# A change to a kernel

A Trainium2 kernel in raw Bass. Each change is traced through the code before it is run; then its result is given, and at the end why.

## The inputs

From the reference program:

~~~python
D_MODEL = 1024
BATCH = 1
SEQ = 256
DEPTH = 2
N_A = DEPTH // 2
N_B = DEPTH - N_A
N_DENSE = (DEPTH + 1) // 2
N_MOE = DEPTH // 2
GLA_HEADS = 4
GLA_DK = D_MODEL // 2 // GLA_HEADS
GLA_DV = D_MODEL // GLA_HEADS
GLA_QK = GLA_HEADS * GLA_DK
GLA_V = GLA_HEADS * GLA_DV
GLA_GATE_RANK = 16
GLA_GATE_NORM = 16.0
GLA_CHUNK = 64
GLA_IN = 2 * GLA_QK + GLA_V + GLA_GATE_RANK + GLA_V
SB_HEADS = 8
SB_HEAD_DIM = D_MODEL // SB_HEADS
SB_BLOCK = 128
FFN_DIM = 2816
N_EXPERTS = 8
TOP_K = 2
EXPERT_DIM = 3584
RMS_EPS = 1e-6
DEPTH_2 = 1
HEAD_DIM = 64
A_HEADS = D_MODEL // 128
B_HEADS = D_MODEL // 256
C_HEADS = D_MODEL // 256
A_DIM = A_HEADS * HEAD_DIM
B_DIM = B_HEADS * HEAD_DIM
C_DIM = C_HEADS * HEAD_DIM
D_MIX = A_DIM + B_DIM + C_DIM
IN_SPLITS = (A_DIM, A_DIM, A_DIM, A_HEADS, 2 * B_DIM, B_DIM, B_HEADS, B_HEADS, B_DIM, C_DIM, C_DIM, C_DIM, C_DIM)
IN_WIDTH = 3 * A_DIM + A_HEADS + 4 * B_DIM + 2 * B_HEADS + 4 * C_DIM
Q_BLOCK = 128
MLSTM_CHUNK = 64
EPS = 1e-6
def setup_inputs(seed=0):
    out = dict(first_inputs(seed))
    for name, value in second_inputs(seed + 1).items():
        if name != "x":
            out[name + "_2"] = value
    return out
def setup_inputs(seed=0):
    import zlib
    import numpy as np
    out = dict(_drawn_inputs(seed))
    spreads = {}
    factors = {'norm_mix_g_2': 2.69,
     'a_q_g_2': 4.95,
     'a_k_g_2': 6.463,
     'out_g_2': 3.938,
     'norm_ffn_g_2': 4.613,
     'ffn_conv_b_2': 4.601}
    for name, (base, spread) in spreads.items():
        noise = np.random.default_rng([zlib.crc32(name.encode()), seed]).standard_normal(out[name].shape)
        drawn = base * np.exp(spread * noise) if base else spread * noise
        out[name] = __import__('jax').numpy.asarray(drawn.astype(out[name].dtype))
    for name, factor in factors.items():
        out[name] = (out[name] * factor).astype(out[name].dtype)
    return out
~~~

## The kernel

This version passes the check below. Parts that the changes do not touch are left out, as marked.

~~~python
def build(nc, IN, out):
    import concourse.bass as bass
    from concourse import mybir
    from contextlib import ExitStack
    F32, F32R, I32 = mybir.dt.float32, mybir.dt.float32r, mybir.dt.int32
    ACT, ALU, AX = mybir.ActivationFunctionType, mybir.AluOpType, mybir.AxisListType
    P = 128
    _, S, D = IN["x"].shape
    TT = S // P
    KD = D // P
    EPS = 1e-6
    NEG = -1e30
    F1 = IN["ffn_w_gate"].shape[2]
    F2 = IN["w_down_2"].shape[1]
    _, NE, _, FE = IN["moe_w_gate"].shape
# ... lines 16 to 25 left out
    EJ = 512
    NEJ = FE // EJ
# ... lines 28 to 41 left out
    with ctx:
        def sb(name, shape, dt=F32):
            return ctx.enter_context(nc.sbuf_tensor(name, shape, dt))
        sems = {}
        def sg(name):
            if name not in sems:
                sems[name] = ctx.enter_context(nc.semaphore(name))
            return sems[name]
# ... lines 50 to 84 left out
        bank = [ctx.enter_context(nc.psum_tensor(f"bank{b}", [P, 512], F32)) for b in range(8)]
        ar_at = [0]
        def ar_reset(at=0):
# ... lines 88 to 95 left out
        at = [0, 0, 0]
# ... lines 97 to 238 left out
        def see(eng, label):
            b, n = turns[label]
            eng.wait_ge(full[b], n + 1)
            return bank[b]
# ... lines 243 to 338 left out
        class Hi(Split):
            def one(self, i):
# ... lines 341 to 346 left out
                nc.scalar.activation(wh[:, i % NW, :], raw[:, i % NR, :], ACT.Copy).then_inc(hi_ready[ph], 1)
# ... lines 348 to 355 left out
        for j in range(NEJ):
# ... lines 357 to 359 left out
        uorder += [("d", NEJ - 1, 0), ("d", NEJ - 1, 1)]
        UC = len(uorder)
# ... lines 362 to 427 left out
        xg = ar(KD * P).rearrange("p (k s) -> p k s", k=KD)
        xgh, xgl = xTh[:, :, 0:P], xTl[:, :, 0:P]
# ... lines 430 to 480 left out
        def _(sp):
# ... lines 482 to 490 left out
            def load_expert(c, e):
                kind, j, k = uorder[c % UC]
                ee = e + c // UC
                to, arrived = moe_raw(c)
                if kind == "d":
# ... lines 496 to 498 left out
                else:
                    src = IN["moe_w_gate" if kind == "g" else "moe_w_up"][0, bass.ds(ee, 1), k * (D // 2):(k + 1) * (D // 2),
# ... lines 501 to 682 left out
        def _(act):
# ... lines 684 to 686 left out
            def split_x(blocks, src=xT, written=None, to=xTh):
                for i, (lab, ix) in enumerate(blocks):
# ... lines 689 to 692 left out
                    A(V.activation(to[ix], src[ix], ACT.Copy), "xh_ready")
# ... lines 694 to 719 left out
            def query(b):
                A(V.activation(g["Q"][:, b * 512:(b + 1) * 512], see(act, ("q", b))[:, :], ACT.Copy, scale=GDK ** -0.5),
                  frees=("q", b))
                hi.upto(pos["q", b] + NW)
            def key(b):
                A(V.activation(g["K"][:, b * 512:(b + 1) * 512], see(act, ("k", b))[:, :], ACT.Copy), frees=("k", b))
# ... lines 726 to 738 left out
            def value(c, t):
                A(V.activation(gv[:, t, c * 512:(c + 1) * 512], see(act, ("v", c, t))[:, :], ACT.Copy), frees=("v", c, t))
# ... lines 741 to 752 left out
            value(0, 0)
            value(0, 1)
            value(1, 0)
            for t in range(TT):
                squares(t, 0)
            value(1, 1)
# ... lines 759 to 769 left out
            def ffn(f, conv):
                for j in range(NJ1):
# ... lines 772 to 781 left out
                        last_tap(0, gp)
                        hi.upto(min(pos[f, j, "g"] + NW, len(pieces) - 1))
                        gone(act, (f, j, "g"))
                        A(V.activation(f_sg[:, j % 2, :], f_cu[:, j % 2, 0:512], ACT.Silu), "silu_" + f)
                        last_tap(1, see(act, (f, j, "u")))
                    else:
                        if j >= 2:
                            act.wait_ge(sg("act_" + f), j - 1)
                        A(V.activation(f_sg[:, j % 2, :], gp[:, :], ACT.Silu), frees=(f, j, "g"))
                    hi.upto(min(pos[f, j, "g"] + NW, len(pieces) - 1))
                    act.wait_ge(sg("act_" + f), j + 1)
                    A(V.activation(acth[:, j % 2, :], f_act[:, j % 2, :], ACT.Copy), "acth_" + f)
                hi.upto(min(pos[f, NJ1 - 1, "d"] + NW - 1, len(pieces) - 1))
            split_x(quarters("n1"))
            hi.upto(pos[("wo", 1), 1] + NW)
            ffn("f1", False)
            norm(lambda t: [("f1", "acc", t, 0), ("f1", "acc", t, 1)])
            split_x(quarters("n2"), written="kv_x")
            hi.upto(pos["sk", 1])
            def value(c, t):
                A(V.activation(sv[:, t, c * 512:(c + 1) * 512], see(act, ("sv", c, t))[:, :], ACT.Copy), frees=("sv", c, t))
            for t in range(TT):
                value(0, t)
            hi.upto(pos[("sv", 0), 1] + NW)
            for b in range(4):
                A(V.activation(skT[:, 2 * b:2 * b + 2, :].rearrange("p h s -> p (h s)"), see(act, ("sk", b))[:, :], ACT.Copy),
                  frees=("sk", b))
                hi.upto(pos["sk", b] + NW)
            for t in range(TT):
                value(1, t)
                split_x(quarters("n2")[2 * t:2 * t + 2], xq)
            hi.upto(pos["sq", 3])
            def decays(hp):
                h2 = slice(2 * hp, 2 * hp + 2)
                for hd in (2 * hp, 2 * hp + 1):
                    A(V.activation(sE[:, hd, :], see(act, ("z", hd))[:, 0:384], ACT.Abs))
                A(V.activation(sE[:, h2, :], sE[:, h2, :], ACT.Exp, scale=-1.0))
            def logs(hp):
                h2 = slice(2 * hp, 2 * hp + 2)
                A(V.activation(sE[:, h2, :], sE[:, h2, :], ACT.Ln, bias=c_one), "sb_ln")
            for b in range(4):
                A(V.activation(sqT[:, 2 * b:2 * b + 2, :].rearrange("p h s -> p (h s)"), see(act, ("sq", b))[:, :],
                               ACT.Copy, scale=float(P) ** -0.5), frees=("sq", b))
                if b < 3:
                    hi.upto(pos["sq", b] + NW)
                if b:
                    decays(b - 1)
                if b == 2:
                    for hp in range(2):
                        logs(hp)
            decays(3)
            for hp in range(2, 4):
                logs(hp)
            for hd in range(SH):
                A(V.activation(sU[:, hd, :], see(act, ("stay", hd))[:, 0:384], ACT.Exp), frees=("stay", hd))
            split_x(head_pairs)
            hi.upto(pos["sq", 3] + NW)
            def moe_hi(at, c):
                s = (M0 + c) % NW
                src, arrived = moe_raw(c)
                act.wait_ge(arrived, at(16 * (PC // NRX), 16 * (c // NRX + 1)))
                if c >= NW:
                    act.wait_ge(sg("moe_used"), at(PC, c - NW + 1))
                V.activation(wh[:, s, :], src, ACT.Copy).then_inc(sg("hi_moe"), 1)
            def at_first(a, b):
                return b
            for c in range(2):
                released(act, N_PRE - NW + c)
                moe_hi(at_first, c)
            norm(lambda t: [("swo", 0, t), ("swo", 1, t)])
            for c in range(2, NW):
                released(act, N_PRE - NW + c)
                moe_hi(at_first, c)
            act.wait_ge(sg("rt_max"), 1)
# ... lines 856 to 866 stand in the diff
                        n = NEJ * i + j
                        act.wait_ge(sg("moe_Tfull"), at(2 * NEJ, n + 1))
                        V.activation(eactTh[:, 4 * (n % 2):4 * (n % 2) + 4, :], bank[4][:, :].rearrange("p (k s) -> p k s", k=4),
                                     ACT.Copy).then_inc(sg("moe_actTh"), 1)
                    for q, (kind, j, k) in enumerate(uorder):
                        c = UC * i + q
                        if kind == "g" and k == 1:
                            n = NEJ * i + j
                            act.wait_ge(sg("moe_used"), at(PC, c + 1))
                            act.wait_ge(sg("moe_act"), at(2 * NEJ, n + 1))
                            V.activation(esg[:, n % 2, :], bank[n % 2][:, :], ACT.Silu).then_inc(sg("moe_silu"), 1)
                        tail = (kind, j, k) == ("d", NEJ - 2, 1)
                        if kind == "g" and k == 1 and j >= 1:
                            actT_hi(j - 1)
                        if (kind, j, k) == ("d", NEJ - 2, 0):
                            actT_hi(NEJ - 1)
                        if kind == "d" and j == NEJ - 1:
                            if k == 0:
                                act.wait_ge(sg("moe_yfull"), at(2, i + 1))
                            else:
                                act.wait_ge(sg("moe_used"), at(PC, UC * (i + 1)))
# ... lines 888 to 893 stand in the diff
                            hi.upto(N_PRE + c + NW - PC)
                        if (kind, j, k) == ("g", 4, 1):
# ... lines 896 to 902 stand in the diff
                A(V.activation(junk, h[:, t, :], ACT.Square, accum_out=ssq[:, 2 * t:2 * t + 1]), "ssq_ready")
                act.wait_ge(sg("hg"), t + 1)
                A(V.activation(junk, xn[:, t, :], ACT.Square, accum_out=ssq[:, 2 * t + 1:2 * t + 2]), "ssq_ready")
            split_x(quarters("n4"))
            for c0, n, to in ((C_AV, AD, b_av), (C_BV, BD, b_bv), (C_BO, BD, b_bo), (C_CI, BD, b_ci), (C_CG, BD, b_cg)):
                act.dma_start(to, IN["b_in_2"][0:1, c0:c0 + n].to_broadcast([P, n])).then_inc(sg("tmb_in"), 16)
            hi.upto(pos["ak", 0])
            act.wait_ge(sg("c_pre"), 1)
            A(V.activation(m["Q"], m["Q"], ACT.Silu))
            A(V.activation(m["K"], m["E"], ACT.Sigmoid, scale=-1.0), "c_sig")
            A(V.activation(m["qt"], m["W"], ACT.Exp, scale=-1.0))
            A(V.activation(lbp, lbp, ACT.Exp), "c_lb")
            A(V.activation(m["qt"], m["qt"], ACT.Ln, bias=c_one), "c_ln")
            hi.upto(pos["ak", 1])
            act.wait_ge(sg("c_ls"), 1)
            A(V.activation(m["W"], m["W"], ACT.Exp), "c_exp")
            act.wait_ge(sg("c_mixd"), 1)
            A(V.activation(m["W"], m["W"], ACT.Ln), "c_ln2")
            act.wait_ge(sg("hl_A"), 1)
            def ahead(i):
                for nm in hl_pieces.get(i - 1, []):
                    if nm in pos:
                        hi.upto(pos[nm] + NW)
                if i == 4:
                    act.wait_ge(sg("row_abs"), 1)
                    A(V.activation(cS[0:72, :], cS[0:72, :], ACT.Exp, scale=-1.0))
                    A(V.activation(mS[0:72, :], mS[0:72, :], ACT.Exp, scale=-1.0))
            exps("hl", m, ahead)
            hi.upto(pos[("av",), 1] + NW)
            act.wait_ge(sg("aqk"), 1)
            A(V.activation(rs[:, 0:4 * S], aq.rearrange("p b s -> p (b s)"), ACT.Square))
            A(V.activation(rs[:, 4 * S:8 * S], ak.rearrange("p b s -> p (b s)"), ACT.Square), "qk_sq")
            A(V.activation(cS[0:72, :], cS[0:72, :], ACT.Ln, bias=c_one[0:72, :]))
            A(V.activation(mS[0:72, :], mS[0:72, :], ACT.Ln, bias=c_one[0:72, :]), "row_ln")
            for i in range(4):
                A(V.activation(rs[:, i * 512:(i + 1) * 512], see(act, ("qkss", i))[:, :], ACT.Ln, scale=1.0 / HD, bias=c_eps),
                  frees=("qkss", i))
            for i in range(2):
                A(V.activation(rs[:, i * 4 * S:(i + 1) * 4 * S], rs[:, i * 4 * S:(i + 1) * 4 * S], ACT.Exp, scale=-0.5), "qk_rstd")
            A(V.activation(cg[:, :, :], cg[:, :, :], ACT.Silu))
            for t in range(TT):
                gone(act, ("bvo", t))
            A(V.activation(bog[:, :, :], bog[:, :, :], ACT.Sigmoid), "gates")
            def probs(hd):
                act.wait_ge(sg("s_max"), hd + 1)
                for t in range(TT):
                    sl = sS[:, hd % 3, 0:P] if t == 0 else sS[:, hd % 3, P:3 * P]
                    k = hd * TT + t
                    A(V.activation(sl, sl, ACT.Exp, bias=nmx[:, k:k + 1], accum_out=asum[:, k:k + 1]), "s_exp")
            probs(0)
            for hd in range(AH):
                if hd + 1 < AH:
                    probs(hd + 1)
                if hd == 2:
                    hi.upto(pos[("w2", 1), 1])
                A(V.activation(pTs[:, hd % 2, :], see(act, ("pT", hd))[:, 0:384], ACT.Copy), frees=("pT", hd))
            act.wait_ge(sg("b_pre"), 12)
            A(V.activation(bc[:, :, :], bc[:, :, :], ACT.Silu), "b_act")
            act.wait_ge(sg("o_fox"), 1)
            A(V.activation(osq[:, 0:TT * AD].rearrange("p (t n) -> p t n", t=TT), o_all[:, :, 0:AD], ACT.Square))
            A(V.activation(osq[:, TT * AD:TT * (AD + BD)].rearrange("p (t n) -> p t n", t=TT), o_all[:, :, AD + BD:D], ACT.Square),
              "o_sq")
            mt = see(act, "mT")[:, :].rearrange("p (a t r) -> p a t r", a=2, t=TT)
            A(V.activation(em.rearrange("p (t h) -> p t h", t=TT), mt[:, 0, :, 0:BH], ACT.Exp, scale=-1.0))
            A(V.activation(iT.rearrange("p (t h) -> p t h", t=TT), mt[:, 1, :, 0:BH], ACT.Copy), frees="mT")
            for hd in range(BH):
                gone(act, ("P2", hd))
                for st in range(TT):
                    sl = Dm[:, hd % 2, 0:S] if st == 0 else Dm[:, hd % 2, S:384]
                    A(V.activation(sl, sl, ACT.Exp, bias=iT[:, st * BH + hd:st * BH + hd + 1]), "d_exp")
            split_x(quarters("yy", True)[0:2])
            act.wait_ge(sg("o_lstm"), 1)
            A(V.activation(osq[:, TT * (AD + BD):TT * D].rearrange("p (t n) -> p t n", t=TT), o_all[:, :, AD:AD + BD], ACT.Square),
              "o_sq")
# ... lines 977 to 983 left out
        def _(dve):
# ... lines 985 to 1258 left out
            C(V.tensor_tensor(cmp1, cmp1, cmp2, ALU.add))
            C(V.tensor_reduce(rank, cmp1, AX.X, ALU.add))
            C(V.tensor_scalar(selx, rank, 1.5, None, ALU.is_lt), "rt_sel")
            C(V.tensor_reduce(mx, lg, AX.X, ALU.max))
            C(V.tensor_tensor(ex, lg, bcast(mx, [P, TT, NE]), ALU.subtract), "rt_max")
            pp = see(dve, "pos")[:, 0:TT * NE].rearrange("p (t e) -> p t e", t=TT)
            C(V.scalar_tensor_tensor(lg, pp, 1.0, selx, ALU.add, ALU.mult), frees="pos")
            for k in range(2):
                C(V.tensor_scalar(pm[:, k * NE:(k + 1) * NE, :], lg.rearrange("p t e -> p e t"), -1.0 - P * k, None, ALU.add))
            iota2 = iota[:, :].unsqueeze(1).to_broadcast([P, TT, P])
            def onehot(u, value):
                pmu = pm[:, bass.ds(u, 1), :].rearrange("p a t -> p (a t)")
                V.tensor_tensor(oh, iota2, pmu.unsqueeze(2).to_broadcast([P, TT, P]), ALU.is_equal).then_inc(sg("moe_oh"), 1)
                dve.wait_ge(sg("moe_oh"), value)
            def gates_now(u):
                V.tensor_copy(gnow, gt[:, bass.ds(u, 1), :].rearrange("p a t -> p (a t)")).then_inc(sg("moe_gates"), 1)
            def gather_out(half, b, value):
                dve.wait_ge(sg("moe_xgfull"), value)
                V.tensor_tensor(xg[:, 4 * half:4 * half + 4, :], b[:, :].rearrange("p (k s) -> p k s", k=4),
                                cols("ffn_norm", KD + 4 * half, 4).unsqueeze(2).to_broadcast([P, 4, P]),
                                ALU.mult).then_inc(sg("moe_xg"), 1)
            def xg_lo(half, value):
                hs = slice(4 * half, 4 * half + 4)
                dve.wait_ge(sg("moe_xh"), value)
                V.tensor_tensor(xgl[:, hs, :], xg[:, hs, :], xgh[:, hs, :].bitcast(F32), ALU.subtract).then_inc(sg("moe_xl"), 1)
            onehot(0, 1)
            C(V.tensor_reduce(cmax[0:1, 0:1], see(dve, "cnt")[0:1, 0:NE], AX.X, ALU.max), frees="cnt")
            C(V.tensor_scalar(cmax[0:1, 1:2], cmax[0:1, 0:1], 60.5, float(NPAIR), ALU.is_gt, ALU.mult))
            C(V.tensor_copy(more_i[0:1, 0:1], cmax[0:1, 1:2]), "more_ready")
            tick("moe_act")
            tick("moe_act")
            tick("moe_h")
            for half in range(2):
                gather_out(half, bank[7 if half == 0 else 0], half + 1)
            for half in range(2):
                xg_lo(half, half + 1)
            dve.wait_ge(sg("rt_exp"), 1)
            C(V.tensor_tensor(ex, ex, selx, ALU.mult))
            C(V.tensor_reduce(exs, ex, AX.X, ALU.add))
            C(V.reciprocal(exs, exs))
            for k in range(2):
                C(V.tensor_tensor(gt[:, k * NE:(k + 1) * NE, :], ex.rearrange("p t e -> p e t"),
                                  exs.unsqueeze(1).to_broadcast([P, NE, TT]), ALU.mult))
            gates_now(0)
            for c in range(2, NW):
                moe_lo_one(at_first, c)
            def experts(at, more_follow):
                for i in range(2):
                    def actT_lo(j):
                        n = NEJ * i + j
                        ks = slice(4 * (n % 2), 4 * (n % 2) + 4)
                        dve.wait_ge(sg("moe_actTh"), at(2 * NEJ, n + 1))
                        V.tensor_tensor(eactTl[:, ks, :], bank[4][:, :].rearrange("p (k s) -> p k s", k=4),
                                        eactTh[:, ks, :].bitcast(F32), ALU.subtract).then_inc(sg("moe_actTl"), 1)
                    def weights_lo(q):
                        if UC * i + q + NW < PC or more_follow:
                            moe_lo_one(at, UC * i + q + NW)
                    for q, (kind, j, k) in enumerate(uorder[:-2]):
                        if kind == "g" and k == 1 and j >= 1:
                            actT_lo(j - 1)
                        if (kind, j, k) == ("d", NEJ - 2, 0):
                            actT_lo(NEJ - 1)
                        if kind == "u" and k == 1:
                            n = NEJ * i + j
                            dve.wait_ge(sg("moe_used"), at(PC, UC * i + q + 1))
                            dve.wait_ge(sg("moe_silu"), at(2 * NEJ, n + 1))
                            V.tensor_tensor(eact[:, n % 2, :], esg[:, n % 2, :], bank[2 + n % 2][:, :],
                                            ALU.mult).then_inc(sg("moe_act"), 1)
                        weights_lo(q)
                        if not more_follow and UC * i + q + NW >= PC:
                            lo.upto(N_PRE + UC * i + q + NW - PC)
                        if kind == "u" and k == 1 and j == 4:
                            dve.wait_ge(sg("moe_ohfull"), at(2, i + 1))
                            V.tensor_copy(ghot, bank[7][:, S:S + 1]).then_inc(sg("moe_ghot"), 1)
# ... lines 1333 to 1347 stand in the diff
                        hs = h[:, t, half * 512:(half + 1) * 512]
                        V.tensor_tensor(hs, hs, bank[(7, 4, 5, 6)[q]][:, :], ALU.add).then_inc(sg("moe_h"), 1)
                    weights_lo(UC - 2)
                    weights_lo(UC - 1)
            more = pairs(dve, experts)
            dve.wait_ge(sg("fg_in"), 16)
            for t in range(TT):
                dve.wait_ge(sg("moe_h"), more * 8 + (8 * NPAIR + 1 - (TT - 1 - t)))
                C(V.tensor_tensor(xn[:, t, :], h[:, t, :], fgain, ALU.mult), "hg")
            def both_means(t):
                a, b = slice(2 * t, 2 * t + 1), slice(2 * t + 1, 2 * t + 2)
                dve.wait_ge(sg("ssq_ready"), ssqs[0] + 2 * (t + 1))
                C(V.tensor_scalar(ms[:, a], ssq[:, a], 1.0 / D, EPS, ALU.mult, ALU.add))
                C(V.tensor_scalar(ms[:, b], ssq[:, b], 1.0 / D, None, ALU.mult))
                C(V.scalar_tensor_tensor(ms[:, b], ms[:, a], EPS, ms[:, b], ALU.mult, ALU.add), "ms_ready")
            def scale_both(t):
                root()
                C(V.tensor_scalar(xn[:, t, :], xn[:, t, :], rstd[:, 2 * t + 1:2 * t + 2], None, ALU.mult), "xn_ready")
            both_means(0)
            scale_both(0)
            both_means(1)
            ssqs[0] += 2 * TT
            tile_first("n4", [(xT, "norm_mix_g_2", 0)], lambda: scale_both(1))
            for t in range(TT):
                C(V.scalar_tensor_tensor(h[:, t, :], h[:, t, :], rstd[:, 2 * t:2 * t + 1], fgain, ALU.mult, ALU.mult))
            lo.upto(N_PRE + NW - 1)
            dve.wait_ge(sg("mix_zero"), 1)
            def fm_bias(dst, lab, nm, r0):
                C(V.tensor_tensor(dst, see(dve, lab)[:, :].rearrange("p (e s) -> p e s", e=2),
                                  bcast(cols(nm, r0, 2), [P, 2, S]), ALU.add), frees=lab)
            q3 = m["Q"].rearrange("p (e s) -> p e s", e=2)
            f3 = m["E"].rearrange("p (e s) -> p e s", e=2)
            fm_bias(q3, ("cqf", 0), "cqf_b", 0)
            lo.upto(pos["aq", 1])
            fm_bias(f3, ("cqf", 1), "cqf_b", 2)
            lbl = cols("lb_logits_2", 0, 2)
            C(V.tensor_tensor(lbp, lbl, lbl, ALU.subtract))
            C(V.scalar_tensor_tensor(m["W"], m["E"], -1.0, m["E"], ALU.mult, ALU.max), "c_pre")
            dve.wait_ge(sg("c_lb"), 1)
            C(V.reciprocal(lb1, lbp))
            C(V.tensor_tensor(lbp, lbp, lb1, ALU.mult))
            C(V.tensor_tensor(lbp, lbp, lbp, ALU.subtract))
            C(V.tensor_scalar(lbp, lbp, 0.0, None, ALU.max))
            C(V.tensor_scalar(lb1, lbp, -1.0, 1.0, ALU.mult, ALU.add))
            dve.wait_ge(sg("c_ln"), 1)
            C(V.scalar_tensor_tensor(m["A"], m["E"], 0.0, m["qt"], ALU.min, ALU.subtract))
            C(V.tensor_scalar(m["W"], m["A"], -1.0, 80.0, ALU.mult, ALU.min), "c_ls")
            C(V.memset(m["E"], 0.0))
            C(V.memset(m["qt"], 0.0))
            dve.wait_ge(sg("c_exp"), 1)
            for b in range(2):
                bs = slice(b * S, (b + 1) * S)
                C(V.tensor_scalar(m["W"][:, bs], m["W"][:, bs], lbp[:, b:b + 1], lb1[:, b:b + 1], ALU.mult, ALU.add))
                C(V.tensor_scalar(m["K"][:, bs], m["K"][:, bs], lb1[:, b:b + 1], None, ALU.mult))
            tick("c_mixd")
            dve.wait_ge(sg("c_ln2"), 1)
            C(V.tensor_tensor(m["A"], m["A"], m["W"], ALU.add), "hl_A")
            rw = slice(0, 72)
            dve.wait_ge(sg("tmb_in"), 16 * 5)
            for t in range(TT):
                ps = see(dve, ("cig", t))
                C(V.tensor_tensor(ci[:, t, :], ps[:, 0:BD], b_ci, ALU.add), "ci")
                C(V.tensor_tensor(cg[:, t, :], ps[:, BD:2 * BD], b_cg, ALU.add), frees=("cig", t))
            def projections(i):
                for nm in hl_pieces.get(i, []):
                    if nm == "rows":
                        for lab in ("cf", "bi", "bf"):
                            see(dve, lab)
                        C(V.memset(xT[:, 0:5, :], 0.0))
                        for lab, dst, k in (("cf", ncS, 0), ("bi", iF, 1), ("bf", nM, 2)):
                            C(V.tensor_scalar(dst[rw, :], see(dve, lab)[rw, 0:S], vT[rw, 0, R_G + 2 + k:R_G + 3 + k], None, ALU.add),
                              frees=lab)
                        C(V.scalar_tensor_tensor(cS[rw, :], ncS[rw, :], -1.0, ncS[rw, :], ALU.mult, ALU.max))
                        C(V.scalar_tensor_tensor(mS[rw, :], nM[rw, :], -1.0, nM[rw, :], ALU.mult, ALU.max), "row_abs")
# ... lines 1422 to 1529 left out
        def _(pe):
            T = nc.tensor
            def take(label):
# ... lines 1533 to 1535 left out
                return bank[b]
# ... lines 1537 to 1595 left out
            def out_proj(nm, between={}):
                def part(c, t, half):
                    lab, i = (nm, c, t), pos[(nm, c), half]
                    ps = take(lab) if half == 0 else bank[turns[lab][0]]
# ... lines 1600 to 1732 left out
            def ffn(f):
                def down(j):
# ... lines 1735 to 1738 left out
                    for t in range(TT):
                        for half in range(2):
                            lab = (f, "acc", t, half)
                            ps = take(lab) if j == 0 else bank[turns[lab][0]]
# ... lines 1743 to 1768 left out
                gone(pe, ("sk", hd // 2))
                gone(pe, ("sq", hd // 2))
                ps = take(("z", hd))
                T.matmul(ps[:, 0:S], skT[:, hd, 0:P], sqT[:, hd, :], start=True, stop=True)
                done(T.matmul(ps[:, S:384], skT[:, hd, P:S], sqT[:, hd, P:S], start=True, stop=True), ("z", hd))
            def sums(hd):
                pe.wait_ge(sg("sb_keep"), hd + 1)
                ps = take(("stay", hd))
                T.matmul(ps[:, 0:384], ident[:, :], sU[:, hd, :], start=True, stop=False)
                T.matmul(ps[:, 0:P], nafter[:, :], sT[:, hd, 0:P], start=False, stop=False)
                T.matmul(ps[:, P:S], nafter[:, :], sT[:, hd, P:S], start=False, stop=False)
                T.matmul(ps[:, P:S], nones, sT[:, hd, S:384], start=False, stop=False)
                done(T.matmul(ps[:, S:384], nafter[:, :], sT[:, hd, S:384], start=False, stop=True), ("stay", hd))
            for b in range(4):
                fm(("sq", b), b == 0)
                if b:
                    for hd in (2 * b - 2, 2 * b - 1):
                        scores(hd)
            pe.wait_ge(sg("masks2"), 1)
            pe.wait_ge(sg("nones"), 1)
            sums(0)
            for hd in (SH - 2, SH - 1):
                scores(hd)
            for hd in range(1, SH):
                sums(hd)
            for c in range(2):
                for t in range(TT):
                    gone(pe, ("sv", c, t))
            for hp in range(SH // 2):
                ps = take(("so", hp))
                for i in range(2):
                    hd = 2 * hp + i
                    pe.wait_ge(sg("sb_wm"), hd + 1)
                    vs = slice(hd * P, (hd + 1) * P)
                    T.matmul(ps[:, i * S:i * S + P], sv[:, 0, vs], sU[:, hd, 0:P], start=True, stop=True)
                    T.matmul(ps[:, i * S + P:(i + 1) * S], sv[:, 0, vs], sU[:, hd, P:S], start=True, stop=False)
                    ins = T.matmul(ps[:, i * S + P:(i + 1) * S], sv[:, 1, vs], sU[:, hd, S:384], start=False, stop=True)
                done(ins, ("so", hp))
            out_proj("swo")
            norm("n3")
            pe.wait_ge(sg("rt_in"), 16)
            ps = take("lg")
            for t in range(TT):
                x_done("n3", [t])
                for k in range(KD):
                    ins = T.matmul(ps[:, t * NE:(t + 1) * NE], xT[:, k, t * P:(t + 1) * P], wrt[:, k, :],
                                   start=(k == 0), stop=(k == KD - 1))
            done(ins, "lg")
            pe.wait_ge(sg("rt_sel"), 1)
            ps = take("pos")
            T.matmul(ps[:, 0:NE], before3[:, 0, :], selx[:, 0, :], start=True, stop=True)
            T.matmul(ps[:, NE:2 * NE], before3[:, 1, :], selx[:, 0, :], start=True, stop=False)
            done(T.matmul(ps[:, NE:2 * NE], before3[:, 0, :], selx[:, 1, :], start=False, stop=True), "pos")
            ps = take("cnt")
            T.matmul(ps[:, 0:NE], before3[:, 1, :], selx[:, 0, :], start=True, stop=False)
            done(T.matmul(ps[:, 0:NE], before3[:, 1, :], selx[:, 1, :], start=False, stop=True), "cnt")
            for b in range(8):
                pe.wait_ge(freed[b], uses_before_moe[b])
            def gather(half, b):
                for k in range(4):
                    kk = 4 * half + k
                    for t in range(TT):
                        ins = T.matmul(b[:, k * P:(k + 1) * P], xn[:, t, kk * P:(kk + 1) * P], oh[:, t, :],
                                       start=(t == 0), stop=(t == TT - 1))
                ins.then_inc(sg("moe_xgfull"), 1)
            pe.wait_ge(sg("moe_oh"), 1)
            gather(0, bank[7])
            gather(1, bank[0])
            def used(ins):
                ins.then_inc(sg("moe_used"), 1)
            def experts(at, more_follow):
                def here(c, k):
                    moe_split(pe, at, c)
                    return of(wh, M0 + c, k), of(wl, M0 + c, k)
# ... lines 1843 to 1848 stand in the diff
                                ins = mm3(b[:, :], xgh[:, kk, :], xgl[:, kk, :], h_[:, k, :], l_[:, k, :], kk == 0, kk == KD - 1)
                            used(ins)
                    def transposed(j):
                        n = NEJ * i + j
                        pe.wait_ge(sg("moe_act"), at(2 * NEJ, n + 3))
                        for k in range(4):
                            ins = T.transpose(bank[4][:, k * P:(k + 1) * P], eact[:, n % 2, k * P:(k + 1) * P], ident[:, :])
                        ins.then_inc(sg("moe_Tfull"), 1)
                    def down(j, between=None):
                        n = NEJ * i + j
                        pe.wait_ge(sg("moe_actTl"), at(2 * NEJ, n + 1))
                        for part in range(2):
                            if part and between is not None:
                                between()
                            h_, l_ = here(UC * i + upos["d", j, part], 2)
                            for k in range(2):
                                kk = 4 * (n % 2) + 2 * part + k
                                for half in range(2):
                                    hs = slice(half * 512, (half + 1) * 512)
                                    ins = mm3(bank[5 + half][:, :], eactTh[:, kk, :], eactTl[:, kk, :], h_[:, k, hs], l_[:, k, hs],
                                              j == 0 and part == 0 and k == 0, False)
                            used(ins)
                    def last_down():
                        n = NEJ * i + NEJ - 1
                        pe.wait_ge(sg("moe_actTl"), at(2 * NEJ, n + 1))
                        for half in range(2):
                            hs = slice(half * 512, (half + 1) * 512)
                            for part in range(2):
                                h_, l_ = here(UC * i + upos["d", NEJ - 1, part], 2)
                                for k in range(2):
                                    kk = 4 * (n % 2) + 2 * part + k
                                    ins = mm3(bank[5 + half][:, :], eactTh[:, kk, :], eactTl[:, kk, :], h_[:, k, hs], l_[:, k, hs],
                                              False, part == 1 and k == 1)
                                if half:
                                    used(ins)
                            if half == 0:
                                ins.then_inc(sg("moe_yfull"), 1)
                    def scatter(t, half, b):
                        hs = slice(half * 512, (half + 1) * 512)
# ... lines 1888 to 1894 stand in the diff
                        gate_up(bank[n % 2], "g", j)
                        if j == 1:
                            pe.wait_ge(sg("moe_h"), at(8, 4 * i + 1))
                        if j:
                            transposed(j - 1)
                        gate_up(bank[2 + n % 2], "u", j)
                        if j == NEJ - 1:
                            down(j - 1, lambda: transposed(NEJ - 1))
                        elif j:
                            down(j - 1)
                        if j == 3:
                            pe.wait_ge(sg("moe_gates"), at(2, i + 1))
                            for t in range(TT):
                                T.transpose(bank[7][:, t * P:(t + 1) * P], oh[:, t, :], ident[:, :])
                            for t in range(TT):
                                ins = T.matmul(bank[7][:, S:S + 1], oh[:, t, :], gnow[:, t:t + 1], start=(t == 0), stop=(t == TT - 1))
                            ins.then_inc(sg("moe_ohfull"), 1)
# ... lines 1912 to 1923 stand in the diff
            pe.wait_ge(sg("more_ready"), 1)
            for pair in range(NPAIR - 2):
                experts(lambda a, b: pair * a + b, True)
            more = pe.value_load(more_i[0:1, 0:1], min_val=0, max_val=NPAIR)
            with pe.Fori(0, more + 1) as again:
                experts(lambda a, b: again * a + ((NPAIR - 2) * a + b), True)
            experts(lambda a, b: more * a + ((NPAIR - 1) * a + b), False)
            pe.wait_ge(sg("moe_h"), more * 8 + (8 * NPAIR + 1))
            norm("n4")
            x_first()
            tm(("cig",), [0])
            x_rest()
            tm(("cig",), [1])
            for b in range(2):
                fm(("cqf", b))
            def rows():
                pe.wait_ge(sg("ws_in"), 96)
                for i, nm in enumerate(("cf", "bi", "bf")):
                    ps = take(nm)
                    for k in range(KD):
                        ins = T.matmul(ps[0:72, 0:S], ws[:, k, WS0[i]:WS0[i] + 72], xT[:, k, :], start=(k == 0), stop=(k == KD - 1))
                    done(ins, nm)
            def project(i):
                for nm in hl_pieces.get(i, []):
                    if nm == "rows":
                        rows()
                    elif nm[0] == "av":
                        tm(("av",), [nm[1]])
                    else:
                        fm(nm)
            levels("hl", m, False, project, lambda: pe.wait_ge(sg("hl_A"), 1))
            tm(("bvo",), [0])
            pe.wait_ge(sg("qk_sq"), 1)
            for i in range(4):
                done(T.matmul(take(("qkss", i))[:, :], pair64[:, :], rs[:, i * 512:(i + 1) * 512], start=True, stop=True),
                     ("qkss", i))
            tm(("bvo",), [1])
            pe.wait_ge(sg("ci"), TT)
            for t in range(TT):
                ps = take(("co", t))
                for hd in range(CH):
                    b, hf = hd // 2, hd % 2
                    o = ps[:, hd * HD:(hd + 1) * HD]
                    cs = slice(hd * HD, (hd + 1) * HD)
                    if t:
                        T.matmul(o, m["crs"][:, hf * 256 + b * P:hf * 256 + (b + 1) * P], ci[:, 0, cs], start=True, stop=False)
                    ins = T.matmul(o, m["att"][:, hf, (2 * t + b) * P:(2 * t + b + 1) * P], ci[:, t, cs], start=(t == 0), stop=True)
                done(ins, ("co", t))
            pe.wait_ge(sg("qk_n"), 2)
            pe.wait_ge(sg("c_rows"), 1)
            ao = [take(("ao", t)) for t in range(TT)]
            def fox_scores(hd):
                b, r = hd // 2, slice(64 * (hd % 2), 64 * (hd % 2) + 64)
                ps = take(("s", hd))
                for t in range(TT):
                    o, ks = (ps[:, 0:P], slice(0, P)) if t == 0 else (ps[:, P:3 * P], slice(0, S))
                    T.matmul(o, aq[r, b, t * P:(t + 1) * P], ak[r, b, ks], start=True, stop=False)
                    ins = T.matmul(o, sel[r, hd, :], ncS[r, ks], start=False, stop=True)
                done(ins, ("s", hd))
            def fox_values(hd):
                gone(pe, ("pT", hd))
                cs = slice(hd * HD, (hd + 1) * HD)
                i0 = T.matmul(ao[0][:, cs], pTs[:, hd % 2, 0:P], av[:, 0, cs], start=True, stop=True)
                T.matmul(ao[1][:, cs], pTs[:, hd % 2, P:S], av[:, 0, cs], start=True, stop=False)
                i1 = T.matmul(ao[1][:, cs], pTs[:, hd % 2, S:384], av[:, 1, cs], start=False, stop=True)
                if hd == AH - 1:
                    done(i0, ("ao", 0))
                    done(i1, ("ao", 1))
            def fox_transposes(hd):
                ps = take(("pT", hd))
                pe.wait_ge(sg("s_exp"), TT * (hd + 1))
                for i in range(3):
                    ins = T.transpose(ps[:, i * P:(i + 1) * P], sS[:, hd % 3, i * P:(i + 1) * P], ident[:, :])
# ... lines 1997 to 2050 left out
def kernel(**inputs):
# ... lines 2052 to 2057 left out
    for name, a in inputs.items():
        a = np.ascontiguousarray(a)
        arrays[f"in_{name}"] = a
        aps[name] = nc.dram_tensor(f"in_{name}", a.shape, mybir.dt.from_np(a.dtype), kind="ExternalInput").ap()
    shape = inputs["x"].shape
    out = nc.dram_tensor("out_0", shape, mybir.dt.float32, kind="ExternalOutput").ap()
# ... lines 2064 to 2066 left out
~~~

## The check

Each version is built for the chip and then run in the instruction-level simulator with its race detector on. The run must end, and the outputs must be finite and agree with the reference within bounds. A version can fail by a data race, a semaphore race, a deadlock, NaN or inf, wrong values, a read of memory that it has not written, or a refusal by the build. The simulator fills memory that was never written with NaN and refuses most reads of bytes that still belong to an earlier tile.

## Change 1, to the kernel above

~~~diff
--- before.py
+++ after.py
@@ -856,11 +856,11 @@
             A(V.activation(ex[:, :, :], ex[:, :, :], ACT.Exp), "rt_exp")
             act.dma_start(fgain, IN["final_norm"].rearrange("(a d) -> a d", a=1).to_broadcast([P, D])).then_inc(sg("fg_in"), 16)
             act.wait_ge(sg("more_ready"), 1)
-            def xg_hi(value):
-                for half in range(2):
-                    act.wait_ge(sg("moe_xg"), value + half)
-                    V.activation(xgh[:, 4 * half:4 * half + 4, :], xg[:, 4 * half:4 * half + 4, :], ACT.Copy).then_inc(sg("moe_xh"), 1)
-            xg_hi(1)
+            def xg_hi(half, value):
+                act.wait_ge(sg("moe_xg"), value)
+                V.activation(xgh[:, 4 * half:4 * half + 4, :], xg[:, 4 * half:4 * half + 4, :], ACT.Copy).then_inc(sg("moe_xh"), 1)
+            for half in range(2):
+                xg_hi(half, half + 1)
             def experts(at, more_follow):
                 for i in range(2):
                     def actT_hi(j):
@@ -888,6 +888,8 @@
                             act.wait_ge(sg("moe_ghot"), at(2, i + 1))
                             V.activation(eyh[:, k * 512:(k + 1) * 512], bank[5 + k][:, :], ACT.Copy,
                                          scale=ghot).then_inc(sg("moe_yh"), 1)
+                            if k == 1:
+                                xg_hi(1, at(4, 2 * i + 4))
                         if c + NW < PC or more_follow:
                             moe_hi(at, c + NW)
                         else:
@@ -896,7 +898,7 @@
                             act.wait_ge(sg("moe_ohfull"), at(2, i + 1))
                             V.activation(ohT[:, :], bank[7][:, 0:S], ACT.Copy).then_inc(sg("moe_ohT"), 1)
                         if tail:
-                            xg_hi(at(4, 2 * i + 3))
+                            xg_hi(0, at(4, 2 * i + 3))
             more = pairs(act, experts, hi)
             for t in range(TT):
                 act.wait_ge(sg("moe_h"), more * 8 + (8 * NPAIR + 1 - (TT - 1 - t)))
@@ -1333,15 +1335,15 @@
                             gates_now(at(2, i + 1))
                             onehot(at(2, i + 1), at(2, i + 2))
                         if (kind, j, k) == ("d", NEJ - 2, 1):
-                            for half in range(2):
-                                gather_out(half, bank[7] if half == 0 else bank[(NEJ * (i + 1)) % 2], at(4, 2 * i + 3 + half))
-                            for half in range(2):
-                                xg_lo(half, at(4, 2 * i + 3 + half))
+                            gather_out(0, bank[7], at(4, 2 * i + 3))
+                            xg_lo(0, at(4, 2 * i + 3))
                     for half in range(2):
                         hs = slice(half * 512, (half + 1) * 512)
                         dve.wait_ge(sg("moe_yh"), at(4, 2 * i + half + 1))
                         V.scalar_tensor_tensor(eyl[:, hs], bank[5 + half][:, :], ghot, eyh[:, hs].bitcast(F32),
                                                ALU.mult, ALU.subtract).then_inc(sg("moe_yl"), 1)
+                    gather_out(1, bank[(NEJ * (i + 1)) % 2], at(4, 2 * i + 4))
+                    xg_lo(1, at(4, 2 * i + 4))
                     for q in range(4):
                         t, half = q % 2, q // 2
                         dve.wait_ge(sg("moe_scfull"), at(8, 4 * i + q + 1))
@@ -1843,6 +1845,8 @@
                 for i in range(2):
                     def gate_up(b, kind, j):
                         for half in range(2):
+                            if kind == "g" and j == 0:
+                                pe.wait_ge(sg("moe_xl"), at(4, 2 * i + 1 + half))
                             h_, l_ = here(UC * i + upos[kind, j, half], 4)
                             for k in range(4):
                                 kk = 4 * half + k
@@ -1888,7 +1892,6 @@
                         T.matmul(b[:, :], ohT[:, t * P:(t + 1) * P], eyh[:, hs], start=True, stop=False)
                         T.matmul(b[:, :], ohT[:, t * P:(t + 1) * P], eyl[:, hs],
                                  start=False, stop=True).then_inc(sg("moe_scfull"), 1)
-                    pe.wait_ge(sg("moe_xl"), at(4, 2 * i + 2))
                     for j in range(NEJ):
                         n = NEJ * i + j
                         pe.wait_ge(sg("moe_act"), at(2 * NEJ, n + 1))
@@ -1912,12 +1915,12 @@
                     pe.wait_ge(sg("moe_oh"), at(2, i + 2))
                     pe.wait_ge(sg("moe_ohT"), at(2, i + 1))
                     gather(0, bank[7])
-                    gather(1, bank[(NEJ * (i + 1)) % 2])
                     last_down()
-                    pe.wait_ge(sg("moe_xg"), at(4, 2 * i + 4))
+                    pe.wait_ge(sg("moe_xg"), at(4, 2 * i + 3))
                     pe.wait_ge(sg("moe_yl"), at(4, 2 * i + 1))
                     scatter(0, 0, bank[7])
                     scatter(1, 0, bank[4])
+                    gather(1, bank[(NEJ * (i + 1)) % 2])
                     pe.wait_ge(sg("moe_yl"), at(4, 2 * i + 2))
                     scatter(0, 1, bank[5])
                     scatter(1, 1, bank[6])
~~~

### Trace

1. The hunks, in order.
   - ACT prologue: `xg_hi` now takes one half per call. It touches `xg`, `xgh`, `moe_xg` and `moe_xh`.
   - ACT, last down piece (`k == 1`): adds `xg_hi(1, at(4, 2 * i + 4))` after the second `eyh`.
   - ACT tail: `xg_hi(0, at(4, 2 * i + 3))` only.
   - DVE: at ("d", NEJ-2, 1) only `gather_out(0)` and `xg_lo(0)`. Half 1 moves after both `eyl` writes. It touches bank 7, bank[(NEJ*(i+1))%2], `moe_xgfull` and `moe_xl`.
   - PE `gate_up`: for "g", j=0, adds a wait on `moe_xl` of 2i+1+half.
   - PE: removes `pe.wait_ge(sg("moe_xl"), at(4, 2 * i + 2))` ahead of the j loop.
   - PE end of expert: `gather(1, ...)` moves after `scatter(1, 0, bank[4])`, and the `moe_xg` wait drops from 2i+4 to 2i+3.

2. Counts. NEJ = 3584/512 = 7, and a pair holds two experts. The prologue takes `moe_xg`, `moe_xh` and `moe_xl` to 2. Expert i=0 raises each to 3 (half 0) and 4 (half 1); i=1 raises them to 5 and 6. The next pair adds 4 through `at(4, ...)`. The new waits ask for 1 and 2 at the first expert, 3 and 4 at the second, then 5 and 6. Each semaphore keeps one incrementing engine, and each threshold names the intended half.

3. ACT and deadlock: can `xg_hi(1)` on ACT close a cycle? At i=0 it waits for `moe_xg` 4, from DVE's `gather_out(1)`, which waits for `moe_xgfull` 4, from PE's `gather(1, bank[1])`. PE gets there after `last_down`, `moe_xg` 3, `moe_yl` 1 and two scatters. ACT has already issued both `eyh` activations, so DVE can produce both `eyl` halves. `last_down` needs `moe_actTl`, which follows `actT_hi(NEJ - 1)`, issued on ACT ahead of `xg_hi(1)`, and weight pieces up to UC-1, converted NW pieces earlier. The chain runs forward and no cycle appears.

4. The lowered PE wait on `moe_xg`: it protected bank 7 before `scatter(0, 0, bank[7])`. The value 2i+3 is `gather_out(0)`, which reads bank 7, so that bank is free. `scatter(0, 1, bank[5])` and bank 6 sit behind `moe_yl` 2i+2, which follows DVE's reads of banks 5 and 6. Both places are closed.

5. `gather(1)` writing its bank at i=0: bank[7 % 2] = bank 1. Its previous user is gate j=5 (n=5), read by ACT's Silu. `transposed(6)` waits `moe_act` 9, meaning two ticks plus seven products, and the sixth product waited on that Silu. The write is ordered. At i=1 the bank is 14 % 2 = 0, last used by n=12; the same count covers it.

6. `xgh`/`xgl` half 1: `gather_out(1)` starts after PE's `gather(1)`, which follows all gate and up matmuls of expert i in TensorE program order. MATMULs complete in that order, as the Trainium skill's TensorE page states. Overwriting `xg`, `xgh` and `xgl` half 1 cannot meet the old expert's reads. The new expert's reads of half 1 stand behind `moe_xl` 2i+2 through the added wait at half=1, and half 0 behind 2i+1. The "u" matmuls come later on PE. The operand data are covered.

7. What else did the removed wait order? `moe_xl` at 2i+2 also proved that DVE had finished `gather_out(1, bank[(NEJ*(i+1))%2])`. The first gate of the next expert goes to `gate_up(bank[n % 2], "g", j)` with n = 7(i+1), j = 0. From i=0 to i=1, n=7 gives bank 1, and the gather bank is also 7 % 2 = 1. From i=1 to the next pair, n=0 gives bank 0, and the gather bank is 14 % 2 = 0. The two are always the same bank.

8. Run of the hand-over from i=0 to i=1.
   - PE: `gather(1, bank[1])` raises `moe_xgfull` to 4; wait `moe_yl` 2; `scatter(0, 1, bank[5])`; `scatter(1, 1, bank[6])`; wait `moe_act` 8; `gate_up(bank[1], "g", 0)` half 0: wait `moe_xl` 3; weight piece 0 of the new expert; `mm3(b[:, :], ..., kk == 0, ...)` overwrites all of bank 1.
   - DVE: `xg_lo(0)` raises `moe_xl` to 3; `eyl` half 0 and half 1 raise `moe_yl` to 2; then `gather_out(1, bank[1])` reads bank 1; then `xg_lo(1)` raises `moe_xl` to 4.

   `moe_xl` 3 and `moe_yl` 2 both come before the bank 1 read on DVE. `moe_act` 8 was already passed by the 9 of `transposed(6)`.

9. Could another PE wait order it? `scatter` begins directly with its matmuls and has no wait. The `moe_h` wait stands at j == 1, after gate j=0. That leaves `here` at half 0, through `moe_split`, whose body is left out. It can wait for the low part of the new piece 0, made on DVE by `weights_lo(UC - NW)`. Only `weights_lo(UC-2)` and `weights_lo(UC-1)` follow `gather_out(1)`; for piece 0 to come from those, NW must be 2 or less. The loops `for c in range(2)` and then `for c in range(2, NW)` make sense only for NW above 2, though its value is not printed. With NW of 3 or more, piece 0's conversion is ahead of the bank 1 read on DVE. On ACT, `moe_hi` for piece 0 likewise precedes `xg_hi(1)`. No order arises.

10. The half=1 wait for 2i+2 comes only after the four half 0 k-steps have written bank 1, so it is too late to protect the read. In the prologue both `gather_out` calls precede `xg_lo(0)` on DVE, so the first expert is safe; the fault begins at the first hand-over.

11. Consequence: the TensorE write of bank 1 and the VectorE read of the same bank and quadrants are unordered. The Trainium skill's PSUM page says a TensorE write and a VectorE read in one bank and quadrant at once raise a collision, and asks for a semaphore by bank. If PE ran ahead, half 1 of `xg` would also take gate sums.

12. Weighing: counts, deadlock, banks 4 to 7 and the operand halves hold. The fault is the gate's first half reusing the gather bank behind a wait that covers only half 0. The race detector should report bank 1 at the change from the first expert to the second. Wrong values would only be a later effect. The remaining doubt is the unprinted NW and `moe_split`.

Verdict before the run: it fails with a data race (chance of passing: 6 in 100).

### Result

The version failed with a data race.

~~~text
PsumBankConflict: PSUM bank conflict (core 0): DVE READ(bank1) and the earlier PE WRITE(bank1) both use PSUM bank 1, partitions 0-31, and nothing orders them: the earlier instruction is PE instruction #3193 and engine DVE is only synchronized with PE instructions through #3177.
Prior Instruction I-10335 :  PE Matmult out=[dt.float32@bank1_set:[[512, 128], [1, 512]]] in=[dt.float32r@wh_set+7680:[[8192, 128], [1, 512]], dt.float32r@xTl_set+768:[[2048, 128], [1, 128]]] start_tensor_calc=False stop_tensor_calc=False tile_size=(128, 128) tile_position=(0, 0)  update:S[moe_used]++1
Current Instruction I-4997 : DVE TensorTensor wait:S[moe_xgfull]>=R[DVE_tmp_4994] out=[dt.float32@arena_set+1170:[[11392, 128], [1, 512]]] in=[dt.float32@bank1_set:[[512, 128], [1, 512]], dt.float32@vT_set+44:[[384, 128], [1, 4], [0, 128]]] op=AluOpType.mult  update:S[moe_xg]++1
~~~

## Trying a fix

Steps 7 to 10 found this fault: PE instruction #3193 is a half 0 gate matmul on bank 1, its `xTl_set+768` matching `kk` 3, and the DVE read waiting on `moe_xgfull` is `gather_out(1)`. The gather needs the gate bank that the next expert takes second.

~~~diff
--- before.py
+++ after.py
@@ -1343,5 +1343,5 @@
                         V.scalar_tensor_tensor(eyl[:, hs], bank[5 + half][:, :], ghot, eyh[:, hs].bitcast(F32),
                                                ALU.mult, ALU.subtract).then_inc(sg("moe_yl"), 1)
-                    gather_out(1, bank[(NEJ * (i + 1)) % 2], at(4, 2 * i + 4))
+                    gather_out(1, bank[(NEJ * i + NEJ - 1) % 2], at(4, 2 * i + 4))
                     xg_lo(1, at(4, 2 * i + 4))
                     for q in range(4):
@@ -1921,5 +1921,5 @@
                     scatter(0, 0, bank[7])
                     scatter(1, 0, bank[4])
-                    gather(1, bank[(NEJ * (i + 1)) % 2])
+                    gather(1, bank[(NEJ * i + NEJ - 1) % 2])
                     pe.wait_ge(sg("moe_yl"), at(4, 2 * i + 2))
                     scatter(0, 1, bank[5])
~~~

The gather now takes bank 0 at i=0 and bank 1 at i=1. Its last user, gate n=6 or 13, was read by Silu before the product that `transposed(NEJ - 1)` awaits. The next gate there is j=1, behind the `moe_xl` wait of half 1, which follows `gather_out(1)`. After the last pair the `moe_h` wait covers the read. What remains is a hidden second fault in left-out lines; a pass is likely. Chance of passing: 90 in 100.

The patched version passed the check.

The run confirms that the report is gone; the patched version was not run on a chip. The two edits cure the race and add no wait, so half 0 of the next expert's first gate can still go ahead of half 1, and nothing of the change is given up. "The gather needs the gate bank" is too strong: a PE wait for `moe_xg` 2i+2 before that gate would also order the accesses.

## Why change 1 failed

The deciding rule is the one in the message: accesses of two engines to one PSUM bank and quadrant, here PE's write and DVE's read, need something that orders them; by the Trainium skill's PSUM page a collision raises an error and mostly gives readers wrong data, so on a chip the run could end with that error and wrong values if the two accesses met, and with wrong values alone if the gate wrote first (not run). Before the change, `pe.wait_ge(sg("moe_xl"), at(4, 2 * i + 2))` ahead of the j loop held PE until DVE had read both gathered halves.

The trace in hindsight. The verdict before the run was right. Step 8 decided it.

Step 7 has one false index: "`moe_xl` at 2i+2 also proved that DVE had finished `gather_out(1, bank[(NEJ*(i+1))%2])`". For that i, the following `xg_lo(1, ...)` brings `moe_xl` to 2i+4; the removed wait reaches that value only with the next expert's i.

Step 9 rested on the unprinted NW and `moe_split`. The message settles both: the `wh_set` row of 8192, at 2048 per piece, gives NW = 4, and nothing orders the pair.

Step 10's half 0 writes are confirmed. DVE's wait in the message uses a register value, so that wait alone does not tell in which pair of experts it caught the race.

To carry over. When one wait covering two halves is split into one per half, list what else it guarded: here a whole PSUM bank, overwritten by the first half's matmuls, had still to be read to produce the second half.
